# A change to a kernel

A Trainium2 kernel in raw Bass for eight cores. Each change is traced through the code before it is run; then its result is given, and at the end why.

## The inputs

From the reference program:

~~~python
D_MODEL = 1024
BATCH = 8
SEQ = 2048
DEPTH = 4
N_MIXERS = 3
N_A_LAYERS = (DEPTH + 2) // 3
N_B_LAYERS = (DEPTH + 1) // 3
N_C_LAYERS = DEPTH // 3
A_CHUNK = 128
A_GROUPS = 8
A_WIDTH = 3 * D_MODEL
A_GROUP_DIM = A_WIDTH // A_GROUPS
B_WIDTH = D_MODEL
B_WINDOWS = (2, 4, 8, 16)
B_GROUPS = len(B_WINDOWS)
B_GROUP_DIM = B_WIDTH // B_GROUPS
C_WIDTH = D_MODEL
C_KERNEL = 31
MLP_HIDDEN = 4 * D_MODEL
EPS = 1e-6
kernel_name = "interleaved_gmlp_pool_conformer_trunk"
def setup_inputs(seed: int = 0) -> dict:
    key = jax.random.key(seed)
    ks = iter(jax.random.split(key, 32))
    def nrm(shape, scale):
        return jax.random.normal(next(ks), shape, jnp.float32) * scale
    def gain(shape, noise=0.05):
        return 1.0 + nrm(shape, noise)
    na, nb, nc = N_A_LAYERS, N_B_LAYERS, N_C_LAYERS
    return {
        "x": nrm((BATCH, SEQ, D_MODEL), 1.0),
        "norm_mix": gain((DEPTH, D_MODEL)),
        "norm_mlp": gain((DEPTH, D_MODEL)),
        "norm_final": gain((D_MODEL,)),
        "a_w_in": nrm((na, D_MODEL, 2 * A_WIDTH), D_MODEL ** -0.5),
        "a_b_in": nrm((na, 2 * A_WIDTH), 0.01),
        "a_vn_g": gain((na, A_WIDTH)),
        "a_vn_b": nrm((na, A_WIDTH), 0.01),
        "a_w_s": nrm((na, A_GROUPS, A_CHUNK, A_CHUNK), A_CHUNK ** -0.5),
        "a_b_s": gain((na, A_GROUPS, A_CHUNK), 0.1),
        "a_w_out": nrm((na, A_WIDTH, D_MODEL), A_WIDTH ** -0.5),
        "b_w_in": nrm((nb, D_MODEL, B_WIDTH), D_MODEL ** -0.5),
        "b_w_grp": nrm((nb, B_GROUPS, B_GROUP_DIM, B_GROUP_DIM), B_GROUP_DIM ** -0.5),
        "b_b_grp": nrm((nb, B_GROUPS, B_GROUP_DIM), 0.01),
        "b_scale": gain((nb, B_WIDTH), 0.1),
        "b_w_out": nrm((nb, B_WIDTH, D_MODEL), B_WIDTH ** -0.5),
        "c_w_in": nrm((nc, D_MODEL, 2 * C_WIDTH), D_MODEL ** -0.5),
        "c_w_dw": nrm((nc, C_KERNEL, C_WIDTH), C_KERNEL ** -0.5),
        "c_b_dw": nrm((nc, C_WIDTH), 0.01),
        "c_ln_g": gain((nc, C_WIDTH)),
        "c_ln_b": nrm((nc, C_WIDTH), 0.01),
        "c_w_out": nrm((nc, C_WIDTH, D_MODEL), C_WIDTH ** -0.5),
        "m_w1": nrm((DEPTH, D_MODEL, MLP_HIDDEN), D_MODEL ** -0.5),
        "m_w2": nrm((DEPTH, MLP_HIDDEN, D_MODEL), MLP_HIDDEN ** -0.5),
    }
~~~

## The kernel

This version passes the check below. Parts that the changes do not touch are left out, as marked.

~~~python
import numpy as np
from contextlib import ExitStack
import concourse.bass as bass
import concourse.mybir as mybir
from concourse.bass_utils import run_bass_kernel_spmd
F32 = mybir.dt.float32
BF16 = mybir.dt.bfloat16
AF = mybir.ActivationFunctionType
ALU = mybir.AluOpType
D = 1024
KC = 8
AW = 3072
# ... lines 13 to 18 left out
NSQ = 5
# ... lines 20 to 41 left out
PCOLS, NPCOL = _pvec_layout()
# ... lines 43 to 46 left out
    pv = np.zeros((128, NPCOL), dtype=np.float32)
# ... lines 48 to 96 left out
    def up(self, sem, *keys, by=1):
        n = self.count.get(sem, 0) + by
        self.count[sem] = n
        for key in keys:
            if self.silent and key in self.at:
                raise ValueError(f"marked twice: {key}")
            self.at[key] = (sem, n)
        return self.sems[sem], by
# ... lines 105 to 112 left out
    def wait_ge(self, key):
        if key is None or self.marks.silent:
            return
        sem, n = self.marks.at[key]
        if self.seen.get(sem, 0) < n:
            self.seen[sem] = n
            self.e.wait_ge(self.marks.sems[sem], n)
class Ring:
# ... lines 121 to 127 left out
    def take(self, use, among=None):
        slot = next(s for s in self.order if among is None or s in among)
        self.order.remove(slot)
        self.order.append(slot)
        old, self.held[slot] = self.held[slot], use
# ... lines 133 to 138 stand in the diff
    return 9 * l + (1 if fb is None else 2 + fb)
def build_program():
    nc = bass.Bass("TRN2", target_bir_lowering=False)
# ... lines 142 to 161 left out
    def sb(name, shape, dt, stack=es):
        return stack.enter_context(nc.sbuf_tensor(name, list(shape), dt))
# ... lines 164 to 172 left out
    up = mark.up
    xT = sb("xT", (128, KC, S), F32)
    pv = sb("pv", (128, NPCOL), F32)
# ... lines 176 to 178 left out
    invc = sb("invc", (128, 16), F32)
    onesm = sb("onesm", (128, 128), BF16)
    epst = sb("epst", (128, 1), F32)
    ring = [sb(f"ring{i}", (128, SLOT_ELEMS), BF16) for i in range(NSLOT)]
    sqb = [sb(f"rsq{i}", (128, 512), BF16) for i in range(NSQ)]
    sdb = [sb(f"rsd{i}", (128, 512), F32) for i in range(2)]
# ... lines 185 to 194 stand in the diff
        a_wmb = sb("a_wmb", (128, 8, 128), BF16, ph)
        a_brow = sb("a_brow", (128, AW), BF16, ph)
        a_uT = sb("a_uT", (128, ACJ, 512), BF16, ph)
        a_gt = [sb(f"a_gt{i}", (128, 512), F32, ph) for i in range(2)]
        a_stats = sb("a_stats", (128, 4, 6, 6), F32, ph)
        a_mv = sb("a_mv", (128, 4, 2), F32, ph)
# ... lines 201 to 207 left out
    with ExitStack() as ph:
# ... lines 209 to 211 left out
        b_pooled = sb("b_pooled", (128, KC, 512), BF16, ph)
        b_bsp = sb("b_bsp", (128, 8), F32, ph)
        b_fx = sb("b_fx", (128, 2, 16), F32, ph)
    with ExitStack() as ph:
        c_reg = sb("c_reg", (128, 32768), BF16, ph)
        c_y = sb("c_y", (128, 2, 512), BF16, ph)
# ... lines 218 to 224 stand in the diff
    c_cT = [h[:].rearrange("p a b -> p (a b)").bitcast(F32) for h in hTp]
    bank_ring, w_ring, sq_ring, sd_ring = Ring(8), Ring(NSLOT), Ring(NSQ), Ring(2)
    def xs(kc, tt):
        return xT[:, kc, tt * 512:(tt + 1) * 512]
    def slot(r, use):
        return r.of.get(use, 0) if mark.silent else r.of[use]
    def bank(use):
        return banks[slot(bank_ring, use)]
# ... lines 233 to 238 stand in the diff
        return ("x", 7, 3, xv(l - 1, 7)) if l else None
    def pe_take(pe, use, among=None):
        i, old = bank_ring.take(use, among)
        if old is not None:
            pe.wait_ge(("drained", old))
        return banks[i]
    def pe_stat(pe, k):
        bk = pe_take(pe, ("stat", k))
        for kc in range(KC):
# ... lines 248 to 287 stand in the diff
            pe_stat(pe, ("f", 3, tt))
        elif tt < 3:
            pe_stat(pe, ("n", l + 1, tt))
    def pe_mixer_a(pe, l):
        def bias_rows():
            for vp in range(6):
                bk = pe_take(pe, ("bv", l, vp))
                pe.wait_ge(("bvr", l))
# ... lines 296 to 302 stand in the diff
                        pe.wait_ge(("wst", l))
# ... lines 304 to 310 stand in the diff
                        pe.e.matmul(bk[:], lhsT=onesf[:], rhs=a_wmf[:, half * 4:half * 4 + 4, :], start=True, stop=True).then_inc(
                            *up("banks", ("rs", l, half)))
                for c in range(4):
                    bk = pe_take(pe, ("v", l, tt, vp, c))
                    pe.wait_ge(("w", "wv", l, tt, vp))
                    pe.wait_ge(("h", l, tt, 7))
                    w = w_slot(("wv", l, tt, vp), 8)
                    for kc in range(KC):
                        mm = pe.e.matmul(bk[:], lhsT=hTp[tt % 2][:, kc, c * 128:(c + 1) * 128], rhs=w[:, kc, :], start=(kc == 0), stop=(kc == 7))
# ... lines 320 to 337 left out
        def o_part(tt):
            for dc in range(KC):
                bk = pe_take(pe, ("o", l, tt, dc))
                pe.wait_ge(("w", "wo", l, tt, dc // 2, 0))
                pe.wait_ge(("w", "wo", l, tt, dc // 2, 1))
                ws = [w_slot(("wo", l, tt, dc // 2, h), 16) for h in range(2)]
                for cj in range(ACJ):
                    pe.wait_ge(("gu", l, tt, cj))
                    mm = pe.e.matmul(bk[:], lhsT=ws[cj // 12][:, cj % 12, dc % 2 * 128:(dc % 2 + 1) * 128], rhs=a_uT[:, cj, :],
                                     start=(cj == 0), stop=(cj == 23))
                keys = [("o", l, tt, dc)] + ([("w_used", ("wo", l, tt, dc // 2, h)) for h in range(2)] if dc % 2 else [])
# ... lines 349 to 357 stand in the diff
            for cj in range(ACJ):
                u_group(tt, cj)
                if l == 0 and tt == 0 and cj == 14:
                    pe_stat(pe, ("n", l, 1))
# ... lines 362 to 368 left out
    def pe_mixer_b(pe, l):
# ... lines 370 to 392 left out
        def o_part(tt, h):
            for dc in range(4 * h, 4 * h + 4):
# ... lines 395 to 398 left out
                for kc in range(KC):
                    mm = pe.e.matmul(bk[:], lhsT=w[:, kc, dc % 4 * 128:(dc % 4 + 1) * 128], rhs=hTp[tt % 2][:, kc, :], start=(kc == 0), stop=(kc == 7))
                keys = [("bo", tt, dc)] + ([("w_used", ("bo", tt, h))] if dc % 4 == 3 else [])
                mm.then_inc(*up("banks", *keys))
        p_part(0)
        p_part(1)
        p_part(2)
        g_part(0)
# ... lines 407 to 414 stand in the diff
        def glu(tt):
            for dc in range(KC):
                for n in ("ca", "cg"):
                    bk = pe_take(pe, (n, tt, dc))
                    pe.wait_ge(("w", n, dc // 4))
                    pe.wait_ge(("h", l, tt, 7))
                    w = w_slot((n, dc // 4), 8)
                    for kc in range(KC):
                        mm = pe.e.matmul(bk[:], lhsT=w[:, kc, dc % 4 * 128:(dc % 4 + 1) * 128], rhs=hTp[tt % 2][:, kc, :], start=(kc == 0), stop=(kc == 7))
                    mm.then_inc(*up("banks", (n, tt, dc)))
        def conv(dc):
# ... lines 426 to 429 left out
            for j in range(4):
                bk = pe_take(pe, ("cv", dc, j), LOW)
                for c in range(8):
                    w0, w1 = (w_slot((n, dc % 2), 32)[:, j * 8 + c, :] for n in ("ca", "cg"))
                    pe.e.matmul(bk[:, c * 64:(c + 1) * 64], lhsT=w0, rhs=y[:, :, j * 8 + c], start=True, stop=False)
                    mm = pe.e.matmul(bk[:, c * 64 + 1:(c + 1) * 64], lhsT=w1, rhs=y[:, 0:63, j * 8 + c], start=False, stop=True)
                keys = [("w_used", (n, dc % 2)) for n in ("ca", "cg")] if j == 3 and dc > 5 else []
                mm.then_inc(*up("banks", ("cv", dc, j), *keys))
        def stat(bm, bq, tt, dc):
            for bk, n in ((bm, "cm"), (bq, "cq")):
                pe.wait_ge(("sq", (n, tt), dc))
# ... lines 441 to 456 stand in the diff
                pe.wait_ge(("z", tt, 7))
                w = w_slot(("co", dc // 4), 8)
                for kc in range(KC):
                    mm = pe.e.matmul(bk[:], lhsT=w[:, kc, dc % 4 * 128:(dc % 4 + 1) * 128], rhs=hTp[tt % 2][:, kc, :], start=(kc == 0), stop=(kc == 7))
                keys = [("co", tt, dc)] + ([("w_used", ("co", dc // 4))] if tt == 3 and dc % 4 == 3 else [])
                mm.then_inc(*up("banks", *keys))
# ... lines 463 to 465 left out
        glu(2)
        glu(3)
        held = [(pe_take(pe, ("cm", tt), HIGH), pe_take(pe, ("cq", tt), HIGH)) for tt in range(2)]
        for dc in range(KC + 2):
            if dc < KC:
                conv(dc)
# ... lines 472 to 483 stand in the diff
        pe.wait_ge(("consts",))
        for l in range(4):
            (pe_mixer_a, pe_mixer_b, pe_mixer_c)[l % 3](pe, l)
            pe_mlp(pe, l)
    def act_squares(act, k, tt, v):
        for kc in range(KC):
            i, old = sq_ring.take((k, kc))
            if old is not None:
                act.wait_ge(("sq_taken", *old))
            act.wait_ge(("x", kc, tt, v))
            act.e.activation(out=sqb[i][:], in_=xs(kc, tt), func=AF.Square).then_inc(*up("squares", ("sq", k, kc)))
    def act_inv(act, k, dst, free):
        act.wait_ge(("stat", k))
        act.wait_ge(free)
        act.e.activation(out=dst, in_=bank(("stat", k))[:], func=AF.Ln, bias=epst[:, 0:1], scale=1.0).then_inc(
            *up("log", ("log", k), ("drained", ("stat", k))))
        act.wait_ge(("log", k))
        act.e.activation(out=dst, in_=dst, func=AF.Exp, scale=-0.5).then_inc(*up("inv", ("inv", k)))
# ... lines 502 to 504 left out
    def act_norm(act, k, tt, v):
        act_squares(act, k, tt, v)
        act_norm_inv(act, k)
    def act_after(act, l, tt):
        if l == 3:
# ... lines 510 to 538 stand in the diff
                    act.wait_ge(("vb", l, tt, vp, c))
                    act.wait_ge(("s", l, tt - 1, 23) if tt else before(l, False))
                    act.e.activation(out=a_v[:, c, vp * 512:(vp + 1) * 512], in_=bank(("v", l, tt, vp, c))[:], func=AF.Gelu_apprx_tanh).then_inc(
                        *up("gelu_v", ("gv", l, tt, vp, c), ("drained", ("v", l, tt, vp, c))))
        def v_root(tt):
            act.wait_ge(("aggr", l, tt))
            act.e.activation(out=a_sdv[:], in_=a_mv[:, :, 1], func=AF.Sqrt, bias=epst[:, 0:1], scale=1.0).then_inc(*up("v_root", ("v_root", l, tt)))
        def u_group(tt, cj):
            act.wait_ge(("u", l, tt, cj))
            act.wait_ge(("o", l, tt - 1, 7) if tt else ("S", l))
# ... lines 549 to 561 stand in the diff
            for cj in range(ACJ):
                u_group(tt, cj)
                if l == 0 and tt == 0 and cj == 10:
                    act_norm(act, ("n", l, 1), 1, 0)
            if tt + 1 < NT:
                v_part(tt + 1)
# ... lines 568 to 573 stand in the diff
            for dc in range(KC):
                act.wait_ge(("p", tt, dc))
                act.wait_ge(("pooled", tt - 2, 0) if tt > 1 else before(l, False))
                act.wait_ge(("halo", tt - 1) if tt > 1 else None)
                act.e.activation(out=b_pext[tt % 2][:, dc, 16:528], in_=bank(("p", tt, dc))[:], func=AF.Copy).then_inc(
                    *up("p", ("pext", tt, dc), ("drained", ("p", tt, dc))))
        def y_part(tt):
            for g in (3, 2, 1, 0):
                for ec in range(2):
                    oc = 2 * g + ec
                    act.wait_ge(("g", tt, g, ec))
                    act.wait_ge(("bsp",))
                    act.wait_ge(("bo", tt - 2, 7) if tt > 1 else ("p", tt + 2, 7))
                    keys = [("y2", tt, g)] if ec else []
                    act.e.activation(out=hTp[tt % 2][:, oc, :], in_=bank(("g", tt, g, ec))[:], func=AF.Identity, bias=b_bsp[:, oc:oc + 1],
                                     scale=pv[:, bs + oc:bs + oc + 1]).then_inc(*up("grp", ("drained", ("g", tt, g, ec)), *keys))
        act_norm(act, ("n", l, 3), 3, xv(l - 1, 7))
        p_part(0)
        p_part(1)
# ... lines 593 to 600 stand in the diff
            for dc in range(KC):
                act.wait_ge(("cg", tt, dc))
                act.wait_ge(("glu", tt, dc - 2) if dc > 1 else ("glu", tt - 1, dc + 6) if tt else before(l, False))
                act.e.activation(out=c_sg[dc % 2][:], in_=bank(("cg", tt, dc))[:], func=AF.Sigmoid).then_inc(
                    *up("sig", ("sig", tt, dc), ("drained", ("cg", tt, dc))))
        def evict(dc):
            for j in (0, 1):
                act.wait_ge(("cv", dc, j))
                act.wait_ge(("acc", dc - 2) if dc > 1 else ("cg", 2 + dc, 7))
                act.e.activation(out=c_cT[dc % 2].rearrange("p (b c) -> p c b", c=32)[:, j * 8:(j + 1) * 8, :],
                                 in_=bank(("cv", dc, j))[:].rearrange("p (c b) -> p c b", b=64), func=AF.Copy).then_inc(
                    *up("conv", ("cT", dc, j), ("drained", ("cv", dc, j))))
        def stat(tt, dc):
            for n, func in (("cm", AF.Identity), ("cq", AF.Square)):
# ... lines 615 to 621 stand in the diff
            act.wait_ge(("cent", tt - 2, 7) if tt > 1 else ("sd_used", ("n", l, 3)))
            act.e.activation(out=c_mean[tt % 2][:], in_=bank(("cm", tt))[:], func=AF.Copy).then_inc(*up("mean", ("drained", ("cm", tt))))
# ... lines 624 to 632 stand in the diff
            act.e.activation(out=hTp[tt % 2][:, dc, :], in_=c_nr[dc % 2][:], func=AF.Silu, bias=pv[:, lb + dc:lb + dc + 1], scale=pv[:, lg + dc:lg + dc + 1]).then_inc(
                *up("z", ("z", tt, dc)))
        glu(0)
        act_norm(act, ("n", l, 3), 3, xv(l - 1, 7))
        glu(1)
        glu(2)
        glu(3)
        for dc in range(KC + 1):
            if dc < KC:
                evict(dc)
            if dc > 0:
                for tt in range(2):
                    stat(tt, dc - 1)
# ... lines 646 to 658 stand in the diff
        for l in range(4):
            (act_mixer_a, act_mixer_b, act_mixer_c)[l % 3](act, l)
            act_mlp(act, l)
    def dve_norm(dve, k, l, tt, v, dst, free):
        sd = sdb[slot(sd_ring, k)]
        g = PCOLS[f"norm_mix{l}"]
        dve.wait_ge(("inv", k))
        dve.wait_ge(("pv",))
        dve.wait_ge(free)
        for kc in range(KC):
            dve.wait_ge(("x", kc, tt, v))
            keys = [("h", l, tt, kc)] + ([("sd_used", k)] if kc == 7 else [])
            dve.e.scalar_tensor_tensor(out=dst[:, kc, :], in0=xs(kc, tt), scalar=pv[:, g + kc:g + kc + 1], in1=sd[:], op0=ALU.mult, op1=ALU.mult).then_inc(
                *up("h", *keys))
    def dve_add(dve, use, dc, tt, v):
        dve.wait_ge(use)
        dve.wait_ge(("x", dc, tt, v - 1))
        dve.e.tensor_tensor(out=xs(dc, tt), in0=bank(use)[:], in1=xs(dc, tt), op=ALU.add).then_inc(
            *up("x_sum", ("x", dc, tt, v), ("drained", use)))
# ... lines 678 to 684 stand in the diff
        g = PCOLS["norm_final"]
        dve.wait_ge(("inv", k))
        for kc in range(KC):
            dve.wait_ge(("x", kc, tt, xv(3, 7)))
# ... lines 689 to 735 stand in the diff
                        g = cj // 3
                        dve.wait_ge(("rs", l, g // 4))
                        keys = {11: [("drained", ("rs", l, 0))], 23: [("drained", ("rs", l, 1)), ("S", l)]}.get(cj, [])
                        dve.e.scalar_tensor_tensor(out=a_S[:, cj, :], in0=bank(("rs", l, g // 4))[:, g % 4 * 128:(g % 4 + 1) * 128],
                                                   scalar=pv[:, vb + cj:vb + cj + 1], in1=a_bsb[:, g, :], op0=ALU.mult, op1=ALU.add).then_inc(
                            *up("gain_bias", *keys))
                for c in range(4):
                    bk = bank(("v", l, tt, vp, c))
                    dve.wait_ge(("v", l, tt, vp, c))
                    dve.wait_ge(("brow", l, vp))
# ... lines 746 to 776 left out
        v0 = 0 if l == 0 else xv(l - 1, 7)
# ... lines 778 to 781 left out
        for tt in range(NT):
            for cj in range(ACJ):
                s_group(tt, cj)
                if l == 0 and tt == 0 and cj == 12:
                    dve_norm(dve, ("n", l, 1), l, 1, v0, hTp[1], None)
            if tt + 1 < NT:
                v_part(tt + 1)
# ... lines 789 to 794 stand in the diff
        bg, bs = PCOLS["b_bgrp"], PCOLS["b_scale"]
        v0 = xv(l - 1, 7)
# ... lines 797 to 842 left out
        dve_norm(dve, ("n", l, 3), l, 3, v0, hTp[1], ("p", 1, 7))
        for i in range(8):
            piece(1, i)
        for tt in range(NT):
            for i in range(8):
# ... lines 848 to 865 stand in the diff
                dve.e.memset(w_slot((n, i), 32).rearrange("p a b -> p (a b)").bitcast(F32), 0.0).then_inc(*up("clear", ("clear", n, i)))
        def spread(dc, q):
            lo, hi = 32 * q, 32 * q + 32
            for part, n in enumerate(("ca", "cg")):
                dve.wait_ge(("toep", dc))
                dve.wait_ge(("clear", n, dc % 2))
                dve.wait_ge(("cv", dc - 2, 3) if dc > 1 else None)
                src = w_slot(("toep", dc), 4)[lo:hi, 2 * (dc % 2) + part, :].rearrange("p (c t) -> p c t", t=32)
                keys = [("spread", dc, q)] if part else []
                dve.e.tensor_copy(out=w_slot((n, dc % 2), 32)[lo:hi, :, lo:hi], in_=src).then_inc(*up("spread", *keys))
        def evict(dc):
            for j in (2, 3):
                dve.wait_ge(("cv", dc, j))
                dve.e.tensor_copy(out=c_cT[dc % 2].rearrange("p (b c) -> p c b", c=32)[:, j * 8:(j + 1) * 8, :],
                                  in_=bank(("cv", dc, j))[:].rearrange("p (c b) -> p c b", b=64)).then_inc(
# ... lines 881 to 887 stand in the diff
            dve.wait_ge(("z", tt - 1, 6) if tt else None)
# ... lines 889 to 903 stand in the diff
            dve.e.tensor_tensor(out=nr[:], in0=nr[:], in1=c_rs[tt % 2], op=ALU.mult).then_inc(*up("cent", ("nr", tt, dc)))
        def back(tt):
# ... lines 906 to 921 stand in the diff
                spread(dc + 2, 2)
# ... lines 923 to 932 stand in the diff
        for l in range(4):
            (dve_mixer_a, dve_mixer_b, dve_mixer_c)[l % 3](dve, l)
            dve_mlp(dve, l)
    def load(pool, use, src):
        i, old = w_ring.take(use)
        if old is not None:
            pool.wait_ge(("w_used", old))
        pool.e.dma_start(out=ring[i][:, 0:src.shape[-1]], in_=src, max_dma_last_dim=8192).then_inc(*up("w_in%d" % i, ("w", *use), by=16))
    def pool_mlp(pool, l):
        for fb in range(8):
# ... lines 943 to 957 left out
        for tt in range(NT):
# ... lines 959 to 978 left out
        for tt in range(NT):
# ... lines 980 to 989 left out
        for dc in range(KC):
# ... lines 991 to 996 left out
        def spread(dc, q):
            lo, hi = 32 * q, 32 * q + 32
            for part, n in enumerate(("ca", "cg")):
                pool.wait_ge(("toep", dc))
                pool.wait_ge(("clear", n, dc % 2))
                pool.wait_ge(("cv", dc - 2, 3) if dc > 1 else None)
                src = w_slot(("toep", dc), 4)[lo:hi, 2 * (dc % 2) + part, :].rearrange("p (c t) -> p c t", t=32)
                keys = ([("spread", dc, q)] + ([("w_used", ("toep", 0))] if dc == 7 else [])) if part else []
                if q == 0:
                    keys = keys[:1]
                pool.e.tensor_copy(out=w_slot((n, dc % 2), 32)[lo:hi, :, lo:hi], in_=src).then_inc(*up("spread_p", *keys))
        toep(0)
        toep(1)
        for dc in range(KC):
# ... lines 1011 to 1054 left out
        for tt in range(NT):
# ... lines 1056 to 1059 left out
        for tt in range(NT):
# ... lines 1061 to 1092 left out
~~~

## The check

Each version is built for the chip and then run in the instruction-level simulator with its race detector on. The run must end, and the outputs must be finite and agree with the reference within bounds. A version can fail by a data race, a semaphore race, a deadlock, NaN or inf, wrong values, a read of memory that it has not written, or a refusal by the build. The simulator fills memory that was never written with NaN and refuses most reads of bytes that still belong to an earlier tile. The race detector takes semaphore waits and drains, with what follows from them, as order. Queue order serves between TensorE's matmuls and transposes, except in the row-tile case below; on another engine it does not order a compute instruction's write after an earlier compute instruction's read, whatever the distance. It also counts as data races, when nothing orders them, two engines on one PSUM bank and 32-partition quadrant, reads included; two matmuls from different row tiles of one tiling mode into one bank and quadrant; and two Pool instructions in which different Q7 cores both read or both write the same 16 partitions, the cores being counted from each operand's start partition. A wait on an engine's compute instruction covers its earlier compute instructions. Most reads of SBUF or PSUM bytes last written under another tensor's name are refused, padding included.

## Change 1, to the kernel above

~~~diff
--- before.py
+++ after.py
@@ -133,6 +133,7 @@
         self.of[use] = slot
         return slot, old
 NT = 4
+UNITS = [(2 * q + e, 2 * p + j) for q in range(4) for p in range(2) for e in range(2) for j in range(2)]
 S = 512 * NT
 PHASES = ("a0", "m0", "b1", "m1", "c2", "m2", "a3", "m3")
 def xv(l, fb=None):
@@ -185,10 +186,12 @@
     hTp = [sb(f"hTp{i}", (128, KC, 512), BF16) for i in range(2)]
     banks = [es.enter_context(nc.psum_tensor(f"bank{i}", [128, 512], F32)) for i in range(8)]
     with ExitStack() as ph:
-        h_all = hTp + [sb(f"m_hT{i}", (128, KC, 512), BF16, ph) for i in (2, 3)]
+        m_rs01 = sb("m_rs01", (128, 2, 512), F32, ph)
         m_aT = [sb(f"m_aT{i}", (128, 4, 512), BF16, ph) for i in range(2)]
         m_rl = [sb(f"m_rl{i}", (128, 512), F32, ph) for i in range(2)]
-        m_rstd = sb("m_rstd", (128, NT, 512), F32, ph)
+        h_all = [sb(f"m_hT{i}", (128, KC, 512), BF16, ph) for i in range(2)] + hTp
+        m_rs23 = sb("m_rs23", (128, 2, 512), F32, ph)
+    m_rstd = [m_rs01[:, 0, :], m_rs01[:, 1, :], m_rs23[:, 0, :], m_rs23[:, 1, :]]
     with ExitStack() as ph:
         a_S = sb("a_S", (128, ACJ, 128), F32, ph)
         a_v = sb("a_v", (128, 4, AW), BF16, ph)
@@ -218,7 +221,9 @@
         c_sg = [sb(f"c_sg{i}", (128, 512), F32, ph) for i in range(2)]
         c_rs1 = sb("c_rs1", (128, 512), F32, ph)
     c_yT = [c_reg[:, 16384 + dc * 2048:16384 + (dc + 1) * 2048].rearrange("p (b c) -> p b c", c=32) for dc in range(KC)]
-    c_acc = [c_reg[:, dc * 4096:(dc + 1) * 4096].bitcast(F32) for dc in range(KC)]
+    c_regf = c_reg[:].bitcast(F32)
+    c_low = c_regf[:, 0:8192].rearrange("p (t c s) -> p t c s", t=2, c=KC)
+    c_up = c_regf[:, 8192:16384].rearrange("p (c t s) -> p c t s", c=KC, t=2)
     c_rs = [c_y[:].rearrange("p a b -> p (a b)").bitcast(F32), c_rs1[:]]
     c_mean = [sdb[0], sdb[1]]
     c_nr = c_sg
@@ -233,6 +238,10 @@
     def w_slot(use, a):
         s = ring[slot(w_ring, use)]
         return s[:].rearrange("p (a b) -> p a b", a=a)
+    def c_acc(dc, tt):
+        return c_low[:, tt, dc, :] if tt < 2 else c_up[:, dc, tt - 2, :]
+    def mlp_free(l):
+        return {0: ("s", l, 3, 23), 1: ("pooled", 3, 0), 2: ("cent", 1, 7)}[l % 3]
     def before(l, mlp):
         if mlp:
             return ("x", 7, 3, xv(l))
@@ -248,40 +257,44 @@
             pe.wait_ge(("sq", k, kc))
             keys = [("sq_taken", k, kc)] + ([("stat", k)] if kc == 7 else [])
             pe.e.matmul(bk[:], lhsT=onesm[:], rhs=sqb[slot(sq_ring, (k, kc))][:], start=(kc == 0), stop=(kc == 7)).then_inc(*up("stat_mm", *keys))
+    def pe_w1(pe, l, i):
+        fb, tt = UNITS[i]
+        for fc in range(4):
+            bk = pe_take(pe, ("w1", l, i, fc))
+            pe.wait_ge(("w", "w1", l, fb))
+            pe.wait_ge(("mh", l, tt, 7))
+            w = w_slot(("w1", l, fb), 8)
+            for kc in range(KC):
+                mm = pe.e.matmul(bk[:], lhsT=w[:, kc, fc * 128:(fc + 1) * 128], rhs=h_all[tt][:, kc, :],
+                                 start=(kc == 0), stop=(kc == 7))
+            keys = [("w1", l, i, fc)] + ([("w_used", ("w1", l, fb))] if tt == 3 and fc == 3 else [])
+            mm.then_inc(*up("banks", *keys))
+    def pe_w2(pe, l, i):
+        fb, tt = UNITS[i]
+        for dc in range(KC):
+            bk = pe_take(pe, ("w2", l, i, dc))
+            pe.wait_ge(("w", "w2", l, fb))
+            pe.wait_ge(("aT", l, i, 3))
+            w = w_slot(("w2", l, fb), 4)
+            for fc in range(4):
+                mm = pe.e.matmul(bk[:], lhsT=w[:, fc, dc * 128:(dc + 1) * 128], rhs=m_aT[i % 2][:, fc, :],
+                                 start=(fc == 0), stop=(fc == 3))
+            keys = [("w2", l, i, dc)] + ([("w_used", ("w2", l, fb))] if tt == 3 and dc == 7 else [])
+            mm.then_inc(*up("banks", *keys))
+            if i == 31 and dc == 5:
+                pe_after(pe, l, 2)
     def pe_mlp(pe, l):
-        def w1(i):
-            fb, tt = divmod(i, NT)
-            if fb == 0:
-                pe_stat(pe, ("m", l, tt))
-            for fc in range(4):
-                bk = pe_take(pe, ("w1", l, i, fc))
-                pe.wait_ge(("w", "w1", l, fb))
-                pe.wait_ge(("mh", l, tt, 7))
-                w = w_slot(("w1", l, fb), 8)
-                for kc in range(KC):
-                    mm = pe.e.matmul(bk[:], lhsT=w[:, kc, fc * 128:(fc + 1) * 128], rhs=h_all[tt][:, kc, :],
-                                     start=(kc == 0), stop=(kc == 7))
-                keys = [("w1", l, i, fc)] + ([("w_used", ("w1", l, fb))] if tt == 3 and fc == 3 else [])
-                mm.then_inc(*up("banks", *keys))
-        def w2(i):
-            fb, tt = divmod(i, NT)
-            for dc in range(KC):
-                bk = pe_take(pe, ("w2", l, i, dc))
-                pe.wait_ge(("w", "w2", l, fb))
-                pe.wait_ge(("aT", l, i, 3))
-                w = w_slot(("w2", l, fb), 4)
-                for fc in range(4):
-                    mm = pe.e.matmul(bk[:], lhsT=w[:, fc, dc * 128:(dc + 1) * 128], rhs=m_aT[i % 2][:, fc, :],
-                                     start=(fc == 0), stop=(fc == 3))
-                keys = [("w2", l, i, dc)] + ([("w_used", ("w2", l, fb))] if tt == 3 and dc == 7 else [])
-                mm.then_inc(*up("banks", *keys))
-        w1(0)
+        first = 2 if l == 2 else 0
+        if first == 0:
+            pe_w1(pe, l, 0)
         for i in range(32):
-            if i + 1 < 32:
-                w1(i + 1)
-            if i > 28:
-                pe_after(pe, l, i - 29)
-            w2(i)
+            if first <= i + 1 < 32:
+                pe_w1(pe, l, i + 1)
+            if i in (1, 2):
+                pe_stat(pe, ("m", l, i + 1))
+            if i in (28, 29):
+                pe_after(pe, l, i - 28)
+            pe_w2(pe, l, i)
         pe_after(pe, l, 3)
     def pe_after(pe, l, tt):
         if l == 3:
@@ -296,7 +309,7 @@
                 pe.e.matmul(bk[:], lhsT=onesm[0:1, :], rhs=a_bvr[:, vp * 512:(vp + 1) * 512], start=True, stop=True).then_inc(*up("banks", ("bv", l, vp)))
         def v_part(tt):
             for vp in range(6):
-                if tt == 0 and vp == 2:
+                if tt == 0 and vp == 3:
                     for half in range(2):
                         bk = pe_take(pe, ("tr", l, half))
                         pe.wait_ge(("consts",))
@@ -304,7 +317,7 @@
                         for j in range(4):
                             tr = pe.e.transpose(out=bk[:, j * 128:(j + 1) * 128], in_=a_wst[:, half * 4 + j, :], identity=ident[:])
                         tr.then_inc(*up("banks", ("tr", l, half)))
-                if tt == 0 and vp == 4:
+                if tt == 0 and vp == 5:
                     for half in range(2):
                         bk = pe_take(pe, ("rs", l, half))
                         pe.wait_ge(("wmf", l, 1))
@@ -349,9 +362,11 @@
                 mm.then_inc(*up("banks", *keys))
                 if dc == 1 and tt + 2 < NT and (l == 0 or tt):
                     pe_stat(pe, ("n", l, tt + 2))
-        bias_rows()
+                if tt == 3 and dc in (1, 3):
+                    pe_stat(pe, ("m", l, dc // 2))
         if l == 0:
             pe_stat(pe, ("n", l, 0))
+        bias_rows()
         v_part(0)
         for tt in range(NT):
             lag = 2 if tt else 8
@@ -407,8 +422,12 @@
         p_part(3)
         for tt in range(NT):
             o_part(tt, 0)
+            if tt == 2:
+                pe_stat(pe, ("m", l, 0))
             if tt + 1 < NT:
                 g_part(tt + 1)
+            if tt == 3:
+                pe_stat(pe, ("m", l, 1))
             o_part(tt, 1)
     LOW, HIGH = (0, 1, 2, 3), (4, 5, 6, 7)
     def pe_mixer_c(pe, l):
@@ -441,16 +460,20 @@
                 keys = [("sq_taken", (n, tt), dc)] + ([(n, tt)] if dc == 7 else [])
                 pe.e.matmul(bk[:], lhsT=onesm[:], rhs=sqb[slot(sq_ring, ((n, tt), dc))][:], start=(dc == 0), stop=(dc == 7)).then_inc(
                     *up("stat_mm", *keys))
-        def back0():
-            bks = [pe_take(pe, ("co", 0, dc)) for dc in range(KC)]
+        def back01(tt):
+            bks = [pe_take(pe, ("co", tt, dc)) for dc in range(KC)]
             for kc in range(KC):
-                pe.wait_ge(("z", 0, kc))
+                pe.wait_ge(("z", tt, kc))
                 for dc in range(KC):
                     pe.wait_ge(("w", "co", dc // 4))
                     w = w_slot(("co", dc // 4), 8)
-                    mm = pe.e.matmul(bks[dc][:], lhsT=w[:, kc, dc % 4 * 128:(dc % 4 + 1) * 128], rhs=hTp[0][:, kc, :], start=(kc == 0), stop=(kc == 7))
+                    mm = pe.e.matmul(bks[dc][:], lhsT=w[:, kc, dc % 4 * 128:(dc % 4 + 1) * 128], rhs=hTp[tt][:, kc, :], start=(kc == 0), stop=(kc == 7))
                     if kc == 7:
-                        mm.then_inc(*up("banks", ("co", 0, dc)))
+                        mm.then_inc(*up("banks", ("co", tt, dc)))
+        def moments(tt):
+            bm, bq = pe_take(pe, ("cm", tt)), pe_take(pe, ("cq", tt))
+            for dc in range(KC):
+                stat(bm, bq, tt, dc)
         def back(tt):
             for dc in range(KC):
                 bk = pe_take(pe, ("co", tt, dc))
@@ -472,12 +495,15 @@
             if dc > 1:
                 for tt in range(2):
                     stat(*held[tt], tt, dc - 2)
-        back0()
-        for tt in (2, 3):
-            bm, bq = pe_take(pe, ("cm", tt)), pe_take(pe, ("cq", tt))
-            for dc in range(KC):
-                stat(bm, bq, tt, dc)
-            back(tt - 1)
+        back01(0)
+        moments(2)
+        back01(1)
+        pe_stat(pe, ("m", l, 0))
+        moments(3)
+        pe_w1(pe, l, 0)
+        back(2)
+        pe_stat(pe, ("m", l, 1))
+        pe_w1(pe, l, 1)
         back(3)
     def pe_program(e):
         pe = Engine(e, mark)
@@ -510,29 +536,33 @@
             act_norm(act, ("f", 3, tt), tt, xv(3, 7))
         elif tt < 3:
             act_norm(act, ("n", l + 1, tt), tt, xv(l, 7))
+    def act_prep(act, l, tt):
+        act_squares(act, ("m", l, tt), tt, xv(l))
+        act_inv(act, ("m", l, tt), m_rstd[tt], mlp_free(l) if tt < 2 else ("cent", 3, 7) if l == 2 else None)
+    def act_w1(act, l, i):
+        for fc in range(4):
+            act.wait_ge(("rl", l, i, fc))
+            act.wait_ge(("w2", l, i - 2, 7) if i > 1 else None)
+            act.e.activation(out=m_aT[i % 2][:, fc, :], in_=m_rl[fc % 2][:], func=AF.Square).then_inc(*up("hidden", ("aT", l, i, fc)))
     def act_mlp(act, l):
-        def w1(i):
-            fb, tt = divmod(i, NT)
-            if fb == 0:
-                act_squares(act, ("m", l, tt), tt, xv(l))
-                act_inv(act, ("m", l, tt), m_rstd[:, tt, :], before(l, True))
-            for fc in range(4):
-                act.wait_ge(("rl", l, i, fc))
-                act.wait_ge(("w2", l, i - 2, 7) if i > 1 else before(l, True))
-                act.e.activation(out=m_aT[i % 2][:, fc, :], in_=m_rl[fc % 2][:], func=AF.Square).then_inc(*up("hidden", ("aT", l, i, fc)))
-        w1(0)
+        first = 2 if l == 2 else 0
+        if first == 0:
+            act_w1(act, l, 0)
         for i in range(32):
-            if i + 1 < 32:
-                w1(i + 1)
-            if i > 28:
-                act_after(act, l, i - 29)
+            if first <= i + 1 < 32:
+                act_w1(act, l, i + 1)
+            if i in (1, 2):
+                act_prep(act, l, i + 1)
+            if i in (28, 29):
+                act_after(act, l, i - 28)
+        act_after(act, l, 2)
         act_after(act, l, 3)
     def act_mixer_a(act, l):
         ia = l // 3
         bu = PCOLS[f"a_bu{ia}"]
         def v_part(tt):
             for vp in range(6):
-                if tt == 0 and vp == 2:
+                if tt == 0 and vp == 3:
                     act.wait_ge(("wmf", l, 1))
                     act.e.activation(out=a_wmb[:], in_=a_wmf, func=AF.Copy).then_inc(*up("wmb", ("wmb", l)))
                 for c in range(4):
@@ -549,13 +579,13 @@
             act.wait_ge(("wmb", l))
             act.e.activation(out=a_uT[:, cj, :], in_=bank(("u", l, tt, cj))[:], func=AF.Gelu_apprx_tanh, bias=pv[:, bu + cj:bu + cj + 1], scale=1.0).then_inc(
                 *up("gelu_u", ("gelu", l, tt, cj), ("drained", ("u", l, tt, cj))))
+        if l == 0:
+            act_norm(act, ("n", l, 0), 0, 0)
         for vp in range(6):
             act.wait_ge(("bv", l, vp))
             act.e.activation(out=a_brow[:, vp * 512:(vp + 1) * 512], in_=bank(("bv", l, vp))[:], func=AF.Copy, scale=float(D)).then_inc(
                 *up("brow", ("brow", l, vp), ("drained", ("bv", l, vp))))
-        if l == 0:
-            act_norm(act, ("n", l, 0), 0, 0)
-            act.wait_ge(("pv",))
+        act.wait_ge(("pv",))
         v_part(0)
         v_root(0)
         for tt in range(NT):
@@ -568,6 +598,9 @@
                 v_root(tt + 1)
             if tt + 2 < NT and (l == 0 or tt):
                 act_norm(act, ("n", l, tt + 2), tt + 2, 0 if l == 0 else xv(l - 1, 7))
+        act.wait_ge(("gate", l, 3, 23))
+        act_prep(act, l, 0)
+        act_prep(act, l, 1)
     def act_mixer_b(act, l):
         bs = PCOLS["b_scale"]
         def p_part(tt):
@@ -593,8 +626,11 @@
         p_part(2)
         y_part(0)
         p_part(3)
-        for tt in range(1, NT):
-            y_part(tt)
+        y_part(1)
+        y_part(2)
+        act_prep(act, l, 0)
+        y_part(3)
+        act_prep(act, l, 1)
     def act_mixer_c(act, l):
         bd, lg, lb = PCOLS["c_bdw"], PCOLS["c_lng"], PCOLS["c_lnb"]
         def glu(tt):
@@ -615,7 +651,7 @@
                 i, old = sq_ring.take(((n, tt), dc))
                 act.wait_ge(("sq_taken", *old))
                 act.wait_ge(("acc", dc))
-                act.e.activation(out=sqb[i][:], in_=c_acc[dc][:, tt * 512:(tt + 1) * 512], func=func, bias=pv[:, bd + dc:bd + dc + 1], scale=1.0).then_inc(
+                act.e.activation(out=sqb[i][:], in_=c_acc(dc, tt), func=func, bias=pv[:, bd + dc:bd + dc + 1], scale=1.0).then_inc(
                     *up("squares", ("sq", (n, tt), dc)))
         def moments(tt):
             act.wait_ge(("cm", tt))
@@ -624,9 +660,11 @@
             act.wait_ge(("cq", tt))
             act.wait_ge(("nr", tt - 2, 7) if tt > 1 else ("yT", 3, 7))
             act.e.activation(out=c_rs[tt % 2], in_=bank(("cq", tt))[:], func=AF.Copy).then_inc(*up("mean", ("mean", tt), ("drained", ("cq", tt))))
-        def ln_root(tt):
+        def ln_inv(tt):
             act.wait_ge(("var", tt))
-            act.e.activation(out=c_rs[tt % 2], in_=c_rs[tt % 2], func=AF.Sqrt, bias=epst[:, 0:1], scale=1.0).then_inc(*up("inv_root", ("c_root", tt)))
+            act.e.activation(out=c_rs[tt % 2], in_=c_rs[tt % 2], func=AF.Ln, bias=epst[:, 0:1], scale=1.0).then_inc(*up("log", ("c_log", tt)))
+            act.wait_ge(("c_log", tt))
+            act.e.activation(out=c_rs[tt % 2], in_=c_rs[tt % 2], func=AF.Exp, scale=-0.5).then_inc(*up("cinv", ("cinv", tt)))
         def ln_chunk(tt, dc):
             act.wait_ge(("nr", tt, dc))
             act.wait_ge(("co", tt - 2, 7) if tt > 1 else ("acc", 7))
@@ -646,13 +684,19 @@
         moments(0)
         moments(1)
         for tt in range(NT):
-            ln_root(tt)
+            ln_inv(tt)
             for dc in range(KC):
                 ln_chunk(tt, dc)
                 if tt in (1, 2):
                     stat(tt + 1, dc)
             if tt in (1, 2):
                 moments(tt + 1)
+            if tt == 1:
+                act_prep(act, l, 0)
+            if tt == 2:
+                act_w1(act, l, 0)
+                act_prep(act, l, 1)
+        act_w1(act, l, 1)
     def act_program(e):
         act = Engine(e, mark)
         act.wait_ge(("consts",))
@@ -678,7 +722,7 @@
     def dve_after(dve, l, tt):
         if l < 3:
             if tt < 2:
-                dve_norm(dve, ("n", l + 1, tt), l + 1, tt, xv(l, 7), hTp[tt], ("w1", l, 28 + tt, 3))
+                dve_norm(dve, ("n", l + 1, tt), l + 1, tt, xv(l, 7), hTp[tt], ("w1", l, 30 + tt, 3))
             return
         k = ("f", 3, tt)
         sd = sdb[slot(sd_ring, k)]
@@ -689,47 +733,50 @@
             keys = [("y", kc, tt)] + ([("sd_used", k)] if kc == 7 else [])
             dve.e.scalar_tensor_tensor(out=xs(kc, tt), in0=xs(kc, tt), scalar=pv[:, g + kc:g + kc + 1], in1=sd[:], op0=ALU.mult, op1=ALU.mult).then_inc(
                 *up("scaled", *keys))
+    def dve_prep(dve, l, tt):
+        g = PCOLS[f"norm_mlp{l}"]
+        dve.wait_ge(mlp_free(l) if tt < 2 else None)
+        dve.wait_ge(("x", 7, tt, xv(l)))
+        for kc in range(KC):
+            dve.e.tensor_scalar(out=h_all[tt][:, kc, :], in0=xs(kc, tt), scalar1=pv[:, g + kc:g + kc + 1], scalar2=None, op0=ALU.mult).then_inc(
+                *up("mh", ("mh", l, tt, kc)))
+    def dve_w1(dve, l, i):
+        fb, tt = UNITS[i]
+        for fc in range(4):
+            dve.wait_ge(("w1", l, i, fc))
+            dve.wait_ge(("inv", ("m", l, tt)))
+            dve.wait_ge(("aT", l, i, fc - 2) if fc > 1 else ("aT", l, i - 1, fc + 2) if i else mlp_free(l))
+            dve.e.scalar_tensor_tensor(out=m_rl[fc % 2][:], in0=bank(("w1", l, i, fc))[:], scalar=0.0, in1=m_rstd[tt], op0=ALU.max, op1=ALU.mult).then_inc(
+                *up("relu", ("rl", l, i, fc), ("drained", ("w1", l, i, fc))))
     def dve_mlp(dve, l):
-        g = PCOLS[f"norm_mlp{l}"]
-        def w1(i):
-            fb, tt = divmod(i, NT)
-            if fb == 0:
-                dve.wait_ge(before(l, True))
-                for kc in range(KC):
-                    dve.wait_ge(("x", kc, tt, xv(l)))
-                    dve.e.tensor_scalar(out=h_all[tt][:, kc, :], in0=xs(kc, tt), scalar1=pv[:, g + kc:g + kc + 1], scalar2=None, op0=ALU.mult).then_inc(
-                        *up("mh", ("mh", l, tt, kc)))
-            for fc in range(4):
-                dve.wait_ge(("w1", l, i, fc))
-                dve.wait_ge(("inv", ("m", l, tt)))
-                dve.wait_ge(("aT", l, i, fc - 2) if fc > 1 else ("aT", l, i - 1, fc + 2) if i else before(l, True))
-                dve.e.scalar_tensor_tensor(out=m_rl[fc % 2][:], in0=bank(("w1", l, i, fc))[:], scalar=0.0, in1=m_rstd[:, tt, :], op0=ALU.max, op1=ALU.mult).then_inc(
-                    *up("relu", ("rl", l, i, fc), ("drained", ("w1", l, i, fc))))
-        def w2(i):
-            fb, tt = divmod(i, NT)
+        first = 2 if l == 2 else 0
+        if first == 0:
+            dve_w1(dve, l, 0)
+        for i in range(32):
+            fb, tt = UNITS[i]
+            if first <= i + 1 < 32:
+                dve_w1(dve, l, i + 1)
+            if i in (1, 2):
+                dve_prep(dve, l, i + 1)
+            if i in (30, 31):
+                dve_after(dve, l, i - 30)
             for dc in range(KC):
                 dve_add(dve, ("w2", l, i, dc), dc, tt, xv(l, fb))
-        w1(0)
-        for i in range(32):
-            if i + 1 < 32:
-                w1(i + 1)
-            if i > 28:
-                dve_after(dve, l, i - 29)
-            w2(i)
+        dve_after(dve, l, 2)
         dve_after(dve, l, 3)
     def dve_mixer_a(dve, l):
         ia = l // 3
         vg, vb = PCOLS[f"a_vng{ia}"], PCOLS[f"a_vnb{ia}"]
         def v_part(tt):
             for vp in range(6):
-                if tt == 0 and vp == 2:
+                if tt == 0 and vp == 3:
                     dve.wait_ge(("consts",))
                     for half in range(2):
                         dve.wait_ge(("tr", l, half))
                         dve.e.tensor_tensor(out=a_wmf[:, half * 4:half * 4 + 4, :], in0=bank(("tr", l, half))[:].rearrange("p (a b) -> p a b", a=4),
                                             in1=cmask[:].unsqueeze(1).broadcast_to([128, 4, 128]), op=ALU.mult).then_inc(
                             *up("masked", ("wmf", l, half), ("drained", ("tr", l, half))))
-                if tt == 0 and vp == 4:
+                if tt == 0 and vp == 5:
                     dve.wait_ge(("bsb", l))
                     dve.wait_ge(("pv",))
                     for cj in range(ACJ):
@@ -789,6 +836,10 @@
                 v_norm(tt + 1)
             if tt + 2 < NT:
                 dve_norm(dve, ("n", l, tt + 2), l, tt + 2, v0, hTp[tt % 2], ("u", l, tt, 23))
+            if tt == 3:
+                dve.wait_ge(("gate", l, 3, 23))
+                dve_prep(dve, l, 0)
+                dve_prep(dve, l, 1)
             for dc in range(KC):
                 dve_add(dve, ("o", l, tt, dc), dc, tt, xv(l))
     def dve_mixer_b(dve, l):
@@ -848,18 +899,19 @@
                 if tt + 2 < NT:
                     piece(tt + 2, i)
                 dve_add(dve, ("bo", tt, i), i, tt, xv(l))
+            if tt in (1, 2):
+                dve_prep(dve, l, tt - 1)
     def dve_mixer_c(dve, l):
         bd = PCOLS["c_bdw"]
         v0 = xv(l - 1, 7)
-        def glu(tt):
-            for dc in range(KC):
-                dve.wait_ge(("ca", tt, dc))
-                dve.wait_ge(("sig", tt, dc))
-                dve.wait_ge(("yT", tt, dc - 2) if dc > 1 else ("yT", tt - 1, dc + 6) if tt else None)
-                dve.e.tensor_tensor(out=c_y[:, dc % 2, :], in0=bank(("ca", tt, dc))[:], in1=c_sg[dc % 2][:], op=ALU.mult).then_inc(
-                    *up("glu", ("glu", tt, dc), ("drained", ("ca", tt, dc))))
-                dve.wait_ge(("glu", tt, dc))
-                dve.e.transpose(out=c_yT[dc][:, tt * 16:(tt + 1) * 16, :].rearrange("p b c -> p (b c)"), in_=c_y[:, dc % 2, :]).then_inc(*up("yT", ("yT", tt, dc)))
+        def glu(tt, dc):
+            dve.wait_ge(("ca", tt, dc))
+            dve.wait_ge(("sig", tt, dc))
+            dve.wait_ge(("yT", tt, dc - 2) if dc > 1 else ("yT", tt - 1, dc + 6) if tt else None)
+            dve.e.tensor_tensor(out=c_y[:, dc % 2, :], in0=bank(("ca", tt, dc))[:], in1=c_sg[dc % 2][:], op=ALU.mult).then_inc(
+                *up("glu", ("glu", tt, dc), ("drained", ("ca", tt, dc))))
+            dve.wait_ge(("glu", tt, dc))
+            dve.e.transpose(out=c_yT[dc][:, tt * 16:(tt + 1) * 16, :].rearrange("p b c -> p (b c)"), in_=c_y[:, dc % 2, :]).then_inc(*up("yT", ("yT", tt, dc)))
         def clear(i):
             dve.wait_ge(("cg", 3, 3 + 4 * i))
             for n in ("ca", "cg"):
@@ -881,7 +933,8 @@
                     *up("conv2", ("cT", dc, j), ("drained", ("cv", dc, j))))
             dve.wait_ge(("cT", dc, 1))
             dve.wait_ge(("cT", dc, 3))
-            dve.e.transpose(out=c_acc[dc], in_=c_cT[dc % 2]).then_inc(*up("acc", ("acc", dc)))
+            dve.e.transpose(out=c_low[:, :, dc, :], in_=c_cT[dc % 2][:, 0:1024]).then_inc(*up("acc"))
+            dve.e.transpose(out=c_up[:, dc, :, :].rearrange("p t s -> p (t s)"), in_=c_cT[dc % 2][:, 1024:2048]).then_inc(*up("acc", ("acc", dc)))
         def ln_head(tt):
             rs, tmp = c_rs[tt % 2], c_nr[0]
             dve.wait_ge(("mean", tt))
@@ -889,15 +942,13 @@
             dve.e.tensor_tensor(out=tmp[:], in0=c_mean[tt % 2][:], in1=c_mean[tt % 2][:], op=ALU.mult).then_inc(*up("var", ("mm", tt)))
             dve.wait_ge(("mm", tt))
             dve.e.tensor_tensor(out=rs, in0=rs, in1=tmp[:], op=ALU.subtract).then_inc(*up("var", ("var", tt)))
-            dve.wait_ge(("c_root", tt))
-            dve.e.reciprocal(out=rs, in_=rs).then_inc(*up("cinv", ("cinv", tt)))
         def ln_chunk(tt, dc):
             nr = c_nr[dc % 2]
             dve.wait_ge(("acc", dc))
             dve.wait_ge(("mean", tt))
             dve.wait_ge(("var", tt))
             dve.wait_ge(("z", tt, dc - 2) if dc > 1 else ("z", tt - 1, dc + 6) if tt else None)
-            dve.e.scalar_tensor_tensor(out=nr[:], in0=c_acc[dc][:, tt * 512:(tt + 1) * 512], scalar=pv[:, bd + dc:bd + dc + 1], in1=c_mean[tt % 2][:],
+            dve.e.scalar_tensor_tensor(out=nr[:], in0=c_acc(dc, tt), scalar=pv[:, bd + dc:bd + dc + 1], in1=c_mean[tt % 2][:],
                                        op0=ALU.add, op1=ALU.subtract).then_inc(*up("cent", ("cent", tt, dc)))
             dve.wait_ge(("cent", tt, dc))
             dve.wait_ge(("cinv", tt))
@@ -906,16 +957,19 @@
             for dc in range(KC):
                 dve_add(dve, ("co", tt, dc), dc, tt, xv(l))
         dve.wait_ge(before(l, False))
-        glu(0)
-        dve_norm(dve, ("n", l, 2), l, 2, v0, hTp[0], ("cg", 0, 7))
-        glu(1)
-        dve_norm(dve, ("n", l, 3), l, 3, v0, hTp[1], ("cg", 1, 7))
-        glu(2)
-        glu(3)
-        for i in range(2):
-            clear(i)
-            spread(i, 2)
-            spread(i, 3)
+        for tt in range(NT):
+            for dc in range(KC):
+                glu(tt, dc)
+                if tt == 3 and dc == 4:
+                    clear(0)
+                if tt == 3 and dc == 6:
+                    spread(0, 2)
+                    spread(0, 3)
+            if tt < 2:
+                dve_norm(dve, ("n", l, tt + 2), l, tt + 2, v0, hTp[tt], ("cg", tt, 7))
+        clear(1)
+        spread(1, 2)
+        spread(1, 3)
         for dc in range(KC):
             evict(dc)
             if dc + 2 < KC:
@@ -923,10 +977,16 @@
                 spread(dc + 2, 3)
         for tt in range(NT):
             ln_head(tt)
-            if tt:
-                back(tt - 1)
             for dc in range(KC):
                 ln_chunk(tt, dc)
+                if tt and dc == 3:
+                    back(tt - 1)
+            if tt == 1:
+                dve_prep(dve, l, 0)
+            if tt == 2:
+                dve_w1(dve, l, 0)
+                dve_prep(dve, l, 1)
+        dve_w1(dve, l, 1)
         back(3)
     def dve_program(e):
         dve = Engine(e, mark)
~~~

### Trace

**Step 1. The hunks in order.**
- `UNITS` reorders the 32 MLP units as (fb, tt).
- The MLP SBUF layout becomes m_rs01, m_aT, m_rl, two m_hT, m_rs23; `h_all[2:4]` becomes hTp.
- `c_acc` splits into c_low (tt 0, 1) and c_up (tt 2, 3).
- `mlp_free` replaces `before(l, True)`.
- PE: `pe_w1`, `pe_w2`, new places for `pe_stat(("m", ...))`, mixer A's transposes and row sums moved to vp 3 and 5, `bias_rows` later, `back01`, `moments`.
- ACT: `act_prep`, `act_w1`, `ln_inv` with Ln/Exp, prep calls inside the mixers.
- DVE: `dve_prep`, `dve_w1`, two transposes per evict, `back` moved into the chunk loop.

**Step 2. Are the unit order and x versions sound?** UNITS runs (0,0),(0,1),(1,0),(1,1),(0,2),(0,3),(1,2),(1,3),(2,0), and ends (6,2),(6,3),(7,2),(7,3). Per tt, fb rises by one each time, so `("x", dc, tt, v - 1)` is always met. The last add is unit 31 (tt 3), so `before(l, False)` still names the end of the MLP. hTp[0] is last read by w1 of unit 30 and hTp[1] by unit 31, which matches `("w1", l, 30 + tt, 3)`.

**Step 3. Does the MLP layout collide with mixer A?** m_rs01 is bytes 0 to 4096, m_aT to 12288, m_rl to 16384, m_hT to 32768, m_rs23 to 36864. a_S takes 12288 bytes and a_v 24576, the same 36864. a_v is freed by `("s", l, 3, 23)`. ACT and DVE also wait on `("gate", l, 3, 23)`, whose writer lies in left-out lines, as does the a_S read. On the printed waits this holds.

**Step 4. Mixer A's moved blocks.** All three engines move together: PE transposes at vp 3, DVE masks at vp 3, ACT copies at vp 3. Row sums go to vp 5 on PE and DVE. ACT's wait on wmf comes after its gelu work for vp 0 to 2, so the banks PE needs get drained. `a_wmf` is a view whose base is left out. `bias_rows` moves behind the norm statistic on PE and ACT alike.

**Step 5. Mixer B.** PE order is o(2,0), stat m0, g(3), o(2,1), o(3,0), stat m1, o(3,1). ACT runs y(2), prep 0, y(3), prep 1. Prep 0 needs x of tt 0, added by DVE in its first trip, and `("pooled", 3, 0)`, from DVE pieces in trip tt = 1. Neither needs later ACT work. No cycle here; b's offsets are partly left out.

**Step 6. Mixer C addresses.** c_low is 2 × 8 × 512 fp32, bytes 0 to 32768; it is freed by cent(1,7), which follows mean(1) and so the ACT squares as well. c_up[dc] is exactly the bytes of c_yT[dc], and the transposes wait for cT(dc,3), hence for conv(dc) to end. One transpose writes a [128, 2, 512] view from a [128, 1024] source; the Trainium skill does not say whether the builder wants equal shapes. The element counts agree.

**Step 7. Mixer C, first back: can PE get past `back01(0)` and `moments(2)`?** `bks = [pe_take(pe, ("co", tt, dc)) for dc in range(KC)]` takes all eight banks for co(0,·). `moments(2)` then needs the banks of co(0,0) and co(0,1), drained by `dve_add` in `back(0)`. DVE calls that at tt = 1 after `ln_chunk(1, 3)`, which waits for z(1,1). ACT produces z(1,0), two squares, z(1,1), two squares: four squares in a ring of `NSQ = 5`, so z(1,1) is reached. DVE runs `back(0)`, the banks drain and PE goes on. This stretch closes, narrowly.

**Step 8. The second back, with the same question.** `back01(1)` takes all eight banks again. The banks of cm(2) and cq(2) come last in the ring; ACT drains them in `moments(2)`, which it reaches after the squares of tt 2. The matmuls wait for z(1,·), all issued. So PE ends `back01(1)` with every bank held by co(1,0) to co(1,7).

PE's next line is `pe_stat(pe, ("m", l, 0))`. Its `pe_take` picks the least recently taken bank, that of co(1,0), and executes `pe.wait_ge(("drained", old))`. The only line that marks this is `("drained", use)` in `dve_add`, called for co(1,0) from `back(1)`.

On DVE, `back(1)` stands in the trip tt = 2: `if tt and dc == 3: back(tt - 1)`. Before it come `ln_head(2)` and `ln_chunk(2, 0)` to `ln_chunk(2, 3)`. The first chunk executes `dve.wait_ge(("cinv", tt))` with tt = 2.

On ACT, cinv(2) is marked by the Exp in `ln_inv(2)`, the first call of trip tt = 2. The end of trip tt = 1 stands in front: `moments(2)`, then `if tt == 1: act_prep(act, l, 0)`. That call does eight squares with keys ("m", 2, 0), then `act_inv`, whose first line is `act.wait_ge(("stat", k))`. The statistic is marked by the last matmul of `pe_stat(("m", 2, 0))`. Even the squares stop earlier: with five buffers the sixth waits for `sq_taken` of the first, set by the same PE statistic.

The ring of waits is therefore:
- PE stat m0 waits for DVE `back(1)`.
- DVE `back(1)` waits for ACT `ln_inv(2)`.
- ACT `ln_inv(2)` waits, behind `act_prep(0)`, for PE stat m0.

Each engine runs its own program in order, and a semaphore wait stops what follows on that engine.

**Step 9. Could anything break the ring?** Another free bank would, but `Ring(8)` has eight slots and all eight belong to co(1,·), none drained before `back(1)`. An earlier drain would too, but DVE's trip tt = 1 calls `back(0)` only, and `dve_prep(0)` afterwards adds nothing from co(1,·). `mark.silent` suppresses waits only in the recording pass. No timing matters.

**Step 10. The rest, briefly.** The MLP tail has stat n2 inside w2(31) after dc 5. It needs the adds of unit 30, which DVE finishes before unit 31, and sd_used of n0, set at i = 30, so it passes. Weight slots depend on the left-out NSLOT, but co slots are loaded after ca and cg, so w1 need not take them first.

**Step 11. Weighing.** The cycle in layer 2 is certain on every schedule. The transpose with unequal ranks is a possible refusal only. Layers 0 and 1 show no race on the printed lines. The forecast is a hang in mixer C: PE at the bank of co(1,0), DVE at cinv(2), ACT in the prep for tt 0.

Verdict before the run: it deadlocks (chance of passing: 3 in 100).

### Result

The version deadlocked.

~~~text
DeadlockException: Deadlock detected!
simulate(): machine quiescent with 5 timeline(s) still parked — deadlock:
  Core 0: DVE waits for ACT, ACT waits for PE, PE waits for DVE.
  Core 0: DVE is stuck at I-7802 (EventSemaphore, just before kernel.py:955): cinv (Sem157) is 2 and must be >= 3. ACT I-2539 (Activation, kernel.py:667) would add 1, but comes 16 instructions after I-2523, where ACT is stuck; 1 more instruction would add to it.
  Core 0: ACT is stuck at I-2523 (EventSemaphore, just before kernel.py:520): stat_mm (Sem114) is 208 and must be >= 209. PE I-21823 (Matmult, kernel.py:259) would add 1, but comes 2 instructions after I-21821, where PE is stuck; 143 more instructions would add to it.
  Core 0: PE is stuck at I-21821 (EventSemaphore, just before kernel.py:259): x_sum (Sem123) is 584 and must be >= 585. DVE I-7817 (TensorTensor, kernel.py:720) would add 1, but comes 15 instructions after I-7802, where DVE is stuck; 567 more instructions would add to it.
  Core 0: PL is stuck at I-471 (EventSemaphore, just before kernel.py:1000): banks (Sem113) is 1306 and must be >= 1326. PE I-21882 (Matmult, kernel.py:268) would add 1, but comes 61 instructions after I-21821, where PE is stuck; 1113 more instructions would add to it.
  Core 0: SP is stuck at I-63 (EventSemaphore, just before kernel.py:1105): x_sum (Sem123) is 584 and must be >= 608. DVE I-7817 (TensorTensor, kernel.py:720) would add 1, but comes 15 instructions after I-7802, where DVE is stuck; 567 more instructions would add to it.
~~~

## Trying a fix

Step 8 found this ring: PE at x_sum 585 (bank of co(1,0)), DVE at cinv 3, ACT at stat_mm 209. One cure is that `pe_stat` takes its bank before the block that fills all eight. `("m", l, 1)` after `back(2)` repeats the slip through `ln_inv(3)`; both move, keeping the ACT order.

~~~diff
--- before.py
+++ after.py
@@ -498,10 +498,10 @@
         back01(0)
         moments(2)
+        pe_stat(pe, ("m", l, 0))
         back01(1)
-        pe_stat(pe, ("m", l, 0))
         moments(3)
         pe_w1(pe, l, 0)
+        pe_stat(pe, ("m", l, 1))
         back(2)
-        pe_stat(pe, ("m", l, 1))
         pe_w1(pe, l, 1)
         back(3)
~~~

Statistic 0 takes the bank of co(0,2), drained by `back(0)`; statistic 1 takes that of co(1,6), drained by `back(1)`. ACT then reaches `ln_inv(2)` and `ln_inv(3)`, and the squares keep PE's order. Later takes close too: `pe_w1` of unit 1 needs only `back(2)`. What remains is the left-out Pool weight order and any race in the MLP of layer 2 or in layer 3 that the hang hid. A pass is more likely than not. Chance of passing: 77 in 100.

The patched version passed the check.

The run confirms that both statistics get a bank and that kernel and MLP layouts end without a race; it was in the simulator, not on a chip. The patch cures the ring by order alone and adds no wait. `back01(1)` now queues behind the squares of tt 0, and `back(2)` behind those of tt 1. The second move was not tested alone. Beyond bank takes, `pe_w1` of unit 1 also waits for `mh` and its weights.

## Why change 1 failed

The rule is the code's: each engine runs its program in order, so a wait holds everything behind it, and a bank is free only once its reader has drained it. In the passing kernel ACT did its part of the `("m", l, tt)` statistics in `act_mlp`, after the mixer, so none stood before `ln_root`, whose place `ln_inv` now takes. A chip would hang too: the debugging skill page names unsatisfiable semaphore waits as a cause.

The trace in hindsight. The forecast was right, and step 8 decided it. The trace did not follow the second ring, around stat m1 and `back(2)`, which has the same form; no run showed it alone. The result settles the doubt of step 6: the patched version keeps the transpose into the `c_low` view, so neither the build nor the simulator refuses it. Layers 0 and 1 ran to the end, which agrees with steps 2 to 5 on waits, and the patched version passed the MLP tail of step 10. Steps 3, 4, 5 and 10 leaned partly on left-out lines: the gate's writer, the base of `a_wmf`, mixer B's offsets and NSLOT.

To carry over. When a later stage's statistic is moved into a pipeline whose PE part has just taken every PSUM bank, find which instruction drains the next bank. Then check that nothing in front of that drain waits, directly or through another engine, for work that PE issues only after the blocked bank take.
